# A change to a kernel

A Trainium2 kernel in raw Bass. Each change is traced through the code before it is run; then its result is given, and at the end why.

## The inputs

From the reference program:

~~~python
D_MODEL = 2048
BATCH = 1
SEQ = 256
DEPTH = 1
DEC_BATCH = 8
DEC_SEQ = 1
PAST_LEN = 2048
PAGE_SIZE = 128
HEAD_DIM = 128
HEADS_PER_GROUP = 4
ATT_GROUPS = ((128, 1), (512, 4), (2048, 16))
N_ATT_GROUPS = len(ATT_GROUPS)
N_ATT_HEADS = N_ATT_GROUPS * HEADS_PER_GROUP
ATT_WIDTH = N_ATT_HEADS * HEAD_DIM
ATT_OUT_WIDTH = HEADS_PER_GROUP * HEAD_DIM
ATT_SCALE = HEAD_DIM ** -0.5
ROPE_THETA = 10000.0
QBLOCK = 128
SSM_WIDTH = D_MODEL // 2
SSM_GROUP = 16
SSM_GROUPS = SSM_WIDTH // SSM_GROUP
SSM_STATE = 64
D_FF = ((8 * D_MODEL // 3 + 127) // 128) * 128
IN_WIDTH = 3 * ATT_WIDTH + SSM_WIDTH + 2 * D_MODEL
RMS_EPS = 1e-6
kernel_name = "dilated_attn_s5_gated_macaron_step"
~~~

The reference program's inputs, by name, type and shape:

~~~text
x_prompt: float32 [1, 256, 2048]
x_sample: float32 [8, 1, 2048]
cache_kv_w128: float32 [1, 8, 2, 128, 4, 128]
cache_kv_w512: float32 [1, 8, 2, 512, 4, 128]
cache_kv_w2048: float32 [1, 8, 2, 2048, 4, 128]
state_ssm_re: float32 [1, 8, 64, 64]
state_ssm_im: float32 [1, 8, 64, 64]
ffn1_norm: float32 [1, 2048]
ffn1_w_gate: float32 [1, 2048, 5504]
ffn1_w_up: float32 [1, 2048, 5504]
ffn1_w_down: float32 [1, 5504, 2048]
mix_norm: float32 [1, 2048]
w_in: float32 [1, 2048, 9728]
q_norm: float32 [1, 12, 128]
k_norm: float32 [1, 12, 128]
ssm_lambda_re: float32 [1, 64, 64]
ssm_lambda_im: float32 [1, 64, 64]
ssm_log_dt: float32 [1, 64]
ssm_b_re: float32 [1, 64, 64, 16]
ssm_b_im: float32 [1, 64, 64, 16]
ssm_c_re: float32 [1, 64, 16, 64]
ssm_c_im: float32 [1, 64, 16, 64]
ssm_d: float32 [1, 1024]
glu_w: float32 [1, 1024, 1024]
glu_b: float32 [1, 1024]
w_attn_branch: float32 [1, 512, 2048]
w_ssm_branch: float32 [1, 1024, 2048]
w_out: float32 [1, 2048, 2048]
ffn2_norm: float32 [1, 2048]
ffn2_w_gate: float32 [1, 2048, 5504]
ffn2_w_up: float32 [1, 2048, 5504]
ffn2_w_down: float32 [1, 5504, 2048]
~~~

## The kernel

This version passes the check below. Parts that the changes do not touch are left out, as marked.

~~~python
import numpy as np
import concourse.bass as bass
from concourse import mybir
D = 2048
P = 128
KD = D // P
NT = 256
NS = 8
T = NT + NS
FF = 5504
HD = 128
NSLOT = 4
GROUPS = ((128, 1), (512, 4), (2048, 16))
NG = len(GROUPS)
NH = NG * NSLOT
# ... lines 16 to 22 left out
UOFF = 3 * NH * HD
# ... lines 24 to 45 left out
V_NORM, V_HEAD, V_GLU, NV = (0, 16, 32), 48, 72, 80
# ... lines 47 to 107 left out
def build_layer(nc, A, O):
# ... lines 109 to 118 left out
    def tile(name, shape, dt=f32, at=None):
        if at is None:
            at = region(4 * int(np.prod(shape[1:])))
        return nc.alloc_sbuf_tensor_at(name, shape, dt, offset=at)
# ... lines 123 to 133 left out
    rstd = tile("rstd", [P, T])
    sd = tile("sd", [P, T])
    ident, mean_w, head_w, ones = (tile(n, [P, P]) for n in ("ident", "mean_w", "head_w", "ones"))
    vec = tile("vec", [P, NV])
    small = tile("small", [P, 4])
    eps_t, halfpi_t = small[:, 0:1], small[:, 1:2]
    RX = region(CH)
    x_t = tile("x_t", [P, KD, T], f32, RX)
    u4, att_v, qb1 = tiles(RX, CH, ("u4", [P, NTILE, NS + NB + NS]),
                           ("att_v", [P, NSLOT, T]),
                           ("qb1", [P, NSLOT * HD]))
    RG = region(2 * CH)
    xg_hi, xg_lo = tiles(RG, 2 * CH, ("xg_hi", [P, KD, T], f32r), ("xg_lo", [P, KD, T], f32r))
    s_hi, s_lo, zs_v = tiles(RG, 2 * CH, ("s_hi", [P, SC, T], f32r), ("s_lo", [P, SC, T], f32r), ("zs_v", [P, SC, T]))
    y_rows = tile("y_rows", [P, 3, D], f32, RG)
    RA = region(2 * CH)
    act_hi, act_lo = tiles(RA, 2 * CH, ("act_hi", [P, KD, T], f32r), ("act_lo", [P, KD, T], f32r))
    x_rows = tile("x_rows", [P, 3, D], f32, RA)
    gates = tile("gates", [P, 2 * KD, T], f32, RA)
    masks, probs, probs_t, dec_p, dec_diag = tiles(
        RA + CH, CH, ("masks", [P, NG * (P + NT)]), ("probs", [P, NG * (P + NT)]),
        ("probs_t", [P, 9, P]), ("dec_p", [NS * NSLOT, NG * P + NG]), ("dec_diag", [NS * NSLOT, NG, NS * NSLOT]))
    RT = region(5 * 8 * T)
    gate_v, up_v, silu_v, hid_v, sq_v = tiles(RT, 40 * T, *((n, [P, 2, T]) for n in ("gate_v", "up_v", "silu_v", "hid_v", "sq_v")))
    prod = [tile(f"prod{k}", [P, NSLOT, HD], f32, RT + 8 * T * (k + 1)) for k in range(2)]
    sv = tile("sv", [P, 2, 4 * NB], f32, RT + 24 * T)
    squares_v = [sq_v, hid_v]
    att_hi, att_lo = tiles(RT + 8 * T, 32 * T, ("att_hi", [P, NSLOT, T], f32r), ("att_lo", [P, NSLOT, T], f32r))
    RQ = region(8 * T)
# ... lines 163 to 169 stand in the diff
                      ("v_tok", [P, 2, NH * HD]))
    tab0, tab1, z_out, d_tmp, z_in, xs, p_tmp = tiles(
        RM, QKV, ("tab0", [P, TB]), ("tab1", [P, TB]), ("z_out", [P, 2, 4 * NB]), ("d_tmp", [P, 2, 4 * NB]), ("z_in", [P, 2, 4 * NB]),
        ("xs", [P, 2, 4, NS + 1 + NB]), ("p_tmp", [P, 2, 4 * NB]))
    tab = [tab0, tab1]
    zs_hi, zs_lo, yt_v = tiles(RM, QKV, ("zs_hi", [P, SC, T], f32r), ("zs_lo", [P, SC, T], f32r), ("yt_v", [P, SC, T]))
    RR = region(4 * (SC * T + 2 * T + 2 * 512 + 512))
    RRN = top[0] - RR
    u_t, cs, k_rows, s_rows = tiles(RR, RRN, ("u_t", [P, SC, T]), ("cs", [P, 2, T]), ("k_rows", [P, 2, 512]), ("s_rows", [P, 512]))
    ku = [tile(f"ku{k}", [P, NSLOT * HD], f32, RR + 2048 * k) for k in range(4)]
    vu = [tile(f"vu{k}", [P, NSLOT * HD], f32, RR + 2048 * k) for k in range(6)]
    xnew, xtmp, st_rows = tiles(RR, RRN, ("xnew", [P, 2, 256]), ("xtmp", [P, 3, 256]), ("st_rows", [P, 6, P]))
    em_tab, ctmp, b_in, c_in = tiles(RM, top[0] - RM, ("em_tab", [P, 3, NTILE, NB]),
                                           ("ctmp", [P, 2, NTILE, NB // 2]), ("b_in", [P, 2, NTILE, 16]),
                                           ("c_in", [P, 2, SC, 64]))
    prm, pw, npowi, wf, scr = tiles(RM + 40960, top[0] - RM - 40960, ("prm", [P, 4 * NTILE]), ("pw", [P, 2, NTILE, LAGS]),
                                   ("npowi", [P, NTILE, LAGS]), ("wf", [P, 2, NTILE, STEP]), ("scr", [P, 26, NTILE]))
    vec_rows, prm_rows, log_dt, x0_rows = tiles(RM, 4096, ("vec_rows", [P, P]), ("prm_rows", [P, P]), ("log_dt", [P, 2]),
                                                ("x0_rows", [P, 2, 2, P]))
    BASE2 = 4 * (2 * NTILE * NB + NTILE * NB + 2 * NTILE * NB // 2)
    pre, bb_t, ca5, kbig, ca_tmp, im_tmp, c_exp, c_t, b_tmp = tiles(
        RM, BASE2, ("pre", [P, 2, 4, STEP, 2, 16]), ("bb_t", [P, 1024]), ("ca5", [P, 4, 2, LAGS * 32]), ("kbig", [P, 4, P]),
        ("ca_tmp", [P, 2, 4, LAGS * 32]), ("im_tmp", [P, 2, 4, LAGS * 32]),
        ("c_exp", [P, 2, 2, 64]), ("c_t", [P, 2, 4, 32]), ("b_tmp", [P, 2, 4, STEP, 16]))
    x0_t = tile("x0_t", [P, 2, NS, NTILE])
    s_new = tile("s_new", [P, 2, NTILE, NS])
    x_fin = tile("x_fin", [P, 2, NTILE])
    sc_dec = tile("sc_dec", [P, NG, NS, NSLOT])
    kq = tile("kq", [P, NG, NS, NSLOT])
    v_new = tile("v_new", [P, NG, NS, NSLOT])
    qk_new = tile("qk_new", [P, 2, NG, NS, NSLOT])
    pt_dec = tile("pt_dec", [P, NG, NS * NSLOT])
    att_new = tile("att_new", [P, NG, NS * NSLOT])
    stat = tile("stat", [P, 16])
    a_t = tile("a_t", [P, 2, NTILE])
    gm = tile("gm", [P, 2])
    pa = nc.alloc_psum_tensor("pa", [P, 4, 512], f32)
    pb = nc.alloc_psum_tensor("pb", [P, 4, 512], f32)
    ssm_tab = nc.dram_tensor("ssm_tab", [SC, P, TB], f32).ap()
    q_dram = nc.dram_tensor("q_dram", [NG * NS, NSLOT * HD], f32).ap()
    kv_dram = nc.dram_tensor("kv_dram", [2, NG, NS, NSLOT * HD], f32).ap()
    x_dram = nc.dram_tensor("x_dram", [P, KD * T], f32).ap()
    def sems(names):
        return [nc.alloc_semaphore(n) for n in names.split()]
    slab_loaded = [nc.alloc_semaphore(f"slab_loaded{k}") for k in range(RING)]
    hi_ready, lo_ready, slab_used, evacuated = sems("hi_ready lo_ready slab_used evacuated")
    const_ready, samples_loaded, vec_loaded, vec_t, vec_ready, rows_t, x_ready = sems(
        "const_ready samples_loaded vec_loaded vec_t vec_ready rows_t x_ready")
    rows_loaded = [nc.alloc_semaphore(f"rows_loaded{k}") for k in range(4)]
    sq_ready, ssq_ready, ssq_zero, xhi_ready, xlo_ready = sems("sq_ready ssq_ready ssq_zero xhi_ready xlo_ready")
    mean_ready, sd_ready, rstd_ready = sems("mean_ready sd_ready rstd_ready")
    gate_ready, silu_ready, hid_ready, acthi_ready, actlo_ready = sems("gate_ready silu_ready hid_ready acthi_ready actlo_ready")
    par_loaded, dt_loaded, dt_rows, prm_t, prm_ready, dt_ready = sems("par_loaded dt_loaded dt_rows prm_t prm_ready dt_ready")
    angles_ready, trig_ready, den_ready, inv_ready, step_done = sems("angles_ready trig_ready den_ready inv_ready step_done")
    tab_stored, e_stored, b_loaded, pre_ready, bb_done, bbt_ready, ca_ready, ca_im_ready, k_done, kbig_ready = sems(
# ... lines 225 to 232 stand in the diff
    qb_loaded = [nc.alloc_semaphore(f"qb_loaded{k}") for k in range(2)]
    vu_loaded = [nc.alloc_semaphore(f"vu_loaded{k}") for k in range(2)]
    prod_ready, sc_ready, kq_ready, ds_done, dmax_ready, dexp_ready, dec_step, diag_ready, dt_done, dec_ready = sems(
        "prod_ready sc_ready kq_ready ds_done dmax_ready dexp_ready dec_step diag_ready dt_done dec_ready")
    vs_ready, v_step, v_sum_ready, pv_done, pv_read = sems("vs_ready v_step v_sum_ready pv_done pv_read")
    s_done, sm_ready, sm_step, nmax_ready, exp_ready, inv_sum, pn_ready, p_t, pt_ready, att_done, att_read = sems(
        "s_done sm_ready sm_step nmax_ready exp_ready inv_sum pn_ready p_t pt_ready att_done att_read")
    tab_loaded = [nc.alloc_semaphore(f"tab_loaded{k}") for k in range(2)]
    xs_zero, su_done, sv_ready, zr_ready, zi_step, zr_step, scan_ready, xi_ready, xr_ready, y_done, y_read = sems(
        "xs_zero su_done sv_ready zr_ready zi_step zr_step scan_ready xi_ready xr_ready y_done y_read")
    yt_loaded, yl_loaded, gelu_ready, zhi_ready, zlo_ready, sgl_ready, shi_ready, slo_ready = sems(
        "yt_loaded yl_loaded gelu_ready zhi_ready zlo_ready sgl_ready shi_ready slo_ready")
    xnew_step, st_t, st_rows_ready = sems("xnew_step st_t st_rows_ready")
    att_hi_ready, att_lo_ready, sig_ready, prod_s, m_ready, x_back = sems("att_hi_ready att_lo_ready sig_ready prod_s m_ready x_back")
    yt_ready, yrow_ready, stored = sems("yt_ready yrow_ready stored")
    def q_end(name):
        return PH[name].slab0 + PH[name].iters * PH[name].slabs
# ... lines 250 to 257 stand in the diff
    new_caches = [O["kv128_s"][0], O["kv512_s"][0], O["kv2048_s"][0]]
    prompt_kv = [O["kv128_p"][0, 0], O["kv512_p"][0, 0], O["kv2048_p"][0, 0]]
    UNIT_LOAD, UNIT_USE = 17, 13
    UNITS = [(g, b) for g in range(NG) for b in range(NS)]
    E0, M0 = TB_E, TB_M
    block = nc.Block()
    with block:
        @block.sync
        def _(sync):
            n_stored = [0]
            def put(ph, i, j, src, kt=KS, mt=256):
                slot, turn, n = ph.slab(i, j)
                if not below(n, RING):
                    sync.wait_ge(lo_ready, n - (RING - 1))
                dst = raw[:, slot, 0:kt, :]
                if mt == P:
                    dst = raw[:, slot, :, :].rearrange("p a (b m) -> p (a b) m", b=2)
                sync.dma_start(dst, src.rearrange("(k p) m -> p k m", p=P)).then_inc(slab_loaded[slot], 16)
            def cols(w, row, rows, col, width=256):
                return w[row:row + rows, bass.ds(col, width)]
            def shift(g, row, rows, times=1):
                src = caches[g][:, :, bass.ds(row + 1, rows)].rearrange("b t n h d -> (b t) n (h d)")
                dst = new_caches[g][:, :, bass.ds(row, rows)].rearrange("b t n h d -> (b t) n (h d)")
                sync.dma_start(dst, src).then_inc(stored, 16)
                n_stored[0] += 16 * times
            def x_columns(k):
                part = slice(k * D // 4, (k + 1) * D // 4)
                sync.dma_start(x_rows[:, 0:2, part], A["x_prompt"][0].rearrange("(b p) d -> p b d", p=P)[:, :, part]).then_inc(rows_loaded[k], 16)
            def peeled(ph, peel, body):
# ... lines 287 to 326 left out
            for name, col0 in (("u", UOFF), ("q", 0), ("k", NH * HD), ("v", 2 * NH * HD), ("gates_a", GOFF)):
                ph = PH[name]
                for i in range(ph.iters):
                    for j in range(4):
# ... lines 331 to 357 left out
                        if 0 <= v_slab - UNIT_LOAD < len(UNITS):
                            n = v_slab - UNIT_LOAD
                            g, b = UNITS[n]
                            if n == 0:
                                sync.wait_ge(u4_loaded, 16 * 24)
                                sync.wait_ge(rows_stored, QK_STORED)
                                sync.wait_ge(qk_ready, 2 * NH)
# ... lines 365 to 376 left out
            def gates_b(i, ph=PH["gates_b"]):
                for j in range(8):
                    put(ph, i, j, cols(w_in, 512 * (j % 4), 512, GOFF + D + i * 512 + 256 * (j // 4)))
                    if j in (1, 5):
                        h = j // 4
                        if below(i, 1):
                            if h == 0:
                                sync.wait_ge(prod_ready, len(UNITS))
                                sync.wait_ge(qk_ready, 2 * NH)
# ... lines 386 to 439 left out
        def _(act):
# ... lines 441 to 448 left out
            def split_x(c, odd, cnt, gain0, ready, count):
# ... lines 450 to 452 left out
                for u in range(2):
                    ins = act.activation(xg_hi[:, bass.ds(2 * c + u, 1), :], x_t[:, bass.ds(2 * c + u, 1), :],
                                         ACT.Copy, scale=vec[:, bass.ds(gain0 + 2 * c + u, 1)])
                ins.then_inc(xhi_ready, 1)
                act.activation(squares_v[odd][:], x_t[:, bass.ds(2 * c, 2), :], ACT.Square).then_inc(sq_ready, 1)
            def first_hi(c):
                act.wait_ge(rows_t, c + 1)
                for u in range(2):
                    k = 2 * c + u
                    ins = act.activation(xg_hi[:, k:k + 1, :], pb[:, k:k + 1, 0:T], ACT.Copy, scale=vec[:, k:k + 1])
# ... lines 463 to 468 left out
            def root(r):
                act.wait_ge(mean_ready, r + 1)
                act.activation(sd[:], pb[:, 0, 0:T], ACT.Sqrt, bias=eps_t).then_inc(sd_ready, 1)
            def ssm_params(i, j):
                if i == 1 and j == 2:
                    act.wait_ge(prm_t, 1)
                    act.activation(vec[:, KD:NV], pb[:, 1, P + KD:P + NV], ACT.Copy).then_inc(prm_ready, 1)
# ... lines 476 to 497 left out
            def ffn(f):
                names = [f"up{f}0", f"down{f}0", f"up{f}1", f"down{f}1", f"up{f}2", f"single{f}", f"down{f}2"]
                for nm in names:
# ... lines 501 to 514 left out
                    def up(i):
                        h, tile0 = HID0[nm] + i, 10 if w == 1 else 2 * i
                        for j in range(ph.slabs):
                            split_hi(ph, i, j + LEAD)
                            first = nm == "up00" and below(i, 1)
                            if first and j < 2:
                                for c in (2 * j + 4, 2 * j + 5):
                                    split_x(c, c % 2, c, V_NORM[0], x_ready, c + 1)
                            if first and 2 <= j < 5:
                                more_loads(2 * j - 2)
                                more_loads(2 * j - 1)
                            if j == (4 if first else 1) and below(i, 1) and nm in ("up00", "up10"):
                                root(2 * f)
                            if below(i, 2) and nm == "up00":
                                ssm_params(i, j)
                            if j == (6 if first else half - 1):
                                act.wait_ge(gate_ready, h + 1)
                                act.activation(silu_v[:, 0:w], gate_v[:, 0:w], ACT.Silu).then_inc(silu_ready, 1)
                            if nm == "up01":
                                store_table(i, j)
                            if nm == "up01" and j == 4:
                                act.wait_ge(bb_done, i + 1)
                                if not below(i, 1):
                                    act.wait_ge(tab_stored, 48 * i)
                                    act.wait_ge(k_done, i)
                                act.activation(bb_t[:], pb[:, 0:2, :].rearrange("p a b -> p (a b)"), ACT.Copy)
                                act.activation(c_t[:].rearrange("p a b c -> p (a b c)"), pb[:, 2, 0:256], ACT.Copy).then_inc(bbt_ready, 1)
                            if j == ph.slabs - 1:
                                act.wait_ge(hid_ready, h + 1)
                                act.activation(act_hi[:, bass.ds(tile0, w), :], hid_v[:, 0:w], ACT.Copy).then_inc(acthi_ready, 1)
                    loop(act, ph, up, 2 if nm == "up00" else 1 if nm in ("up10", "up01") else 0)
                    if nm == "up01":
                        store_table(SC, 1)
            def head_sq_root(x, j):
# ... lines 549 to 564 stand in the diff
                        if e >= 12:
                            act.activation(v_tok[:, :, 256 * (e - 12):256 * (e - 11)], rows, ACT.Copy).then_inc(rows_ready, 1)
                            continue
                        if e % 2 == 0 and e > 6:
                            act.wait_ge(rows_stored, 8 * (e - 6))
                        t0 = 1 if e < 8 else 0
                        act.activation(k_rows[:, t0:2, c0:c0 + 256], rows[:, t0:2], ACT.Copy).then_inc(rows_ready, 1)
                if (x, j) == (14, 0):
                    act.wait_ge(qk_ready, 2 * NH)
                    for kv in range(2):
                        for g in range(NG):
                            n = kv * NH + g * NSLOT
                            ins = act.activation(qk_new[:, kv, g], qk[:, n:n + NSLOT, NT:T].rearrange("p h b -> p b h"), ACT.Copy)
                    ins.then_inc(qk_new_ready, 1)
                if (x, j) == (14, 1):
                    act.wait_ge(samples_t, 1)
                    act.activation(s_rows[0:SAMPLES, 0:2 * HD], pb[0:SAMPLES, 3, 0:2 * HD], ACT.Copy).then_inc(samples_ready, 1)
                if (x, j) == (18, 2):
                    act.wait_ge(samples_t, 2)
                    act.activation(s_rows[0:SAMPLES, 2 * HD:3 * HD], pb[0:SAMPLES, 3, 0:HD], ACT.Copy).then_inc(samples_ready, 1)
            def attention(i, j):
                h = i // 2
                if i % 2 == 0 and j == 1:
                    act.wait_ge(nmax_ready, h + 1)
                    act.activation(probs[:, 0:NG * P], probs[:, 0:NG * P], ACT.Exp, bias=stat[:, 2:3], accum_out=stat[:, 4:5])
                    act.activation(probs[:, NG * P:], probs[:, NG * P:], ACT.Exp, bias=stat[:, 3:4], accum_out=stat[:, 5:6]).then_inc(exp_ready, 1)
                if i % 2 == 0 and j == 3:
                    act.wait_ge(inv_sum, h + 1)
                    act.activation(probs[:, 0:NG * P], probs[:, 0:NG * P], ACT.Copy, scale=stat[:, 6:7])
# ... lines 594 to 601 left out
                if i == 5 and j == 0:
                    act.wait_ge(dmax_ready, 1)
                    act.activation(dec_p[:], pb[0:32, 3, 0:NG * P + NG], ACT.Exp, bias=stat[0:32, 9:10], scale=SCALE,
# ... lines 605 to 667 left out
            act.activation(small[:, 2:3], eps_t, ACT.Copy)
# ... lines 669 to 709 left out
            def glu(i, ph=PH["glu"]):
                for j in range(4):
                    split_hi(ph, i, j + LEAD)
                    if j % 2 == 1:
# ... lines 714 to 717 left out
                        for u in range(2):
                            ins = act.activation(gate_v[:, u], pa[:, 2 * ph.banks(i, g) + u, 0:T], ACT.Sigmoid,
                                                 bias=vec[:, V_GLU + 2 * c + u:V_GLU + 2 * c + u + 1])
                        ins.then_inc(sgl_ready, 1)
                        act.wait_ge(evacuated, ph.group(i, g) + 1)
                        act.activation(s_hi[:, 2 * c:2 * c + 2], up_v[:], ACT.Copy).then_inc(shi_ready, 1)
# ... lines 724 to 750 left out
        def _(dve):
# ... lines 752 to 757 left out
            def split_x(c, cnt, gain0):
                dve.wait_ge(xhi_ready, cnt + 1)
                for u in range(2):
                    k = 2 * c + u
                    ins = dve.scalar_tensor_tensor(xg_lo[:, bass.ds(k, 1), :], x_t[:, bass.ds(k, 1), :],
                                                   vec[:, bass.ds(gain0 + k, 1)], xg_hi[:, bass.ds(k, 1), :].bitcast(f32),
                                                   ALU.mult, ALU.subtract)
                ins.then_inc(xlo_ready, 1)
            def first_lo(c):
                dve.wait_ge(xhi_ready, c + 1)
                for u in range(2):
                    k = 2 * c + u
                    ins = dve.scalar_tensor_tensor(xg_lo[:, k:k + 1, :], pb[:, k:k + 1, 0:T], vec[:, k:k + 1],
# ... lines 771 to 779 left out
            def root(r):
                dve.wait_ge(sd_ready, r + 1)
                dve.reciprocal(rstd[:], sd[:]).then_inc(rstd_ready, 1)
# ... lines 783 to 822 left out
            def ffn(f):
                for nm in [f"up{f}0", f"down{f}0", f"up{f}1", f"down{f}1", f"up{f}2", f"single{f}", f"down{f}2"]:
# ... lines 825 to 842 left out
                    def up(i):
                        h, a, tile0 = HID0[nm] + i, ACT0[nm] + i, 10 if w == 1 else 2 * i
                        first = nm == "up00" and below(i, 1)
                        for j in range(ph.slabs):
# ... lines 847 to 859 left out
                            if nm == "up00" and not below(i, 1) and below(i, 2) and j == 7:
                                dve.wait_ge(den_ready, 1)
                                dve.reciprocal(scr[:, 12], scr[:, 11]).then_inc(inv_ready, 1)
                            if nm == "up01":
                                ssm_table(i, j)
                            if j == (6 if first else half - 1):
                                b = 2 * ph.banks(i, 0)
                                dve.wait_ge(slab_used, ph.slab(i, j)[2] + 1)
                                dve.tensor_tensor(gate_v[:, 0:w], pa[:, b:b + w, 0:T], rstd[:, None, :].to_broadcast([P, w, T]),
                                                  ALU.mult).then_inc(gate_ready, 1)
                                dve.wait_ge(gate_ready, h + 1)
                                dve.sem_inc(evacuated, 1)
                            if j == ph.slabs - 1:
                                times_rstd(up_v[:, 0:w], ph, i, 1, j, w).then_inc(evacuated, 1)
                                dve.wait_ge(evacuated, ph.group(i, 1) + 1)
                                dve.wait_ge(silu_ready, h + 1)
                                dve.tensor_tensor(hid_v[:, 0:w], silu_v[:, 0:w], up_v[:, 0:w], ALU.mult).then_inc(hid_ready, 1)
                                dve.wait_ge(acthi_ready, a + 1)
                                dve.tensor_tensor(act_lo[:, bass.ds(tile0, w), :], hid_v[:, 0:w],
                                                  act_hi[:, bass.ds(tile0, w), :].bitcast(f32), ALU.subtract).then_inc(actlo_ready, 1)
                    loop(dve, ph, up, 2 if nm == "up00" else 1 if nm in ("up10", "up01") else 0)
            def permuted(ap):
                return ap[:, :, 0:NT].rearrange("p u (c s) -> p u s c", s=STEP)
            def u_out(ph, i):
                b = 2 * ph.banks(i, 0)
                dve.wait_ge(slab_used, ph.slab(i, 3)[2] + 1)
                if i == 0:
                    dve.wait_ge(tab_stored, 16 * 3 * SC)
                    dve.wait_ge(e_stored, 16 * SC)
                dst = u_t[:, 2 * i:2 * i + 2, 0:NT].rearrange("p u (s c) -> p u s c", s=STEP)
                dve.tensor_tensor(dst, permuted(pa[:, b:b + 2, :]),
                                  rstd[:, None, 0:NT].to_broadcast([P, 2, NT]).rearrange("p u (c s) -> p u s c", s=STEP), ALU.mult)
                dve.tensor_tensor(u_t[:, 2 * i:2 * i + 2, NT:T], pa[:, b:b + 2, NT:T],
# ... lines 893 to 906 stand in the diff
                    dve.wait_ge(s_done, h + 1)
                    if h:
                        dve.wait_ge(p_t, h)
                    n0 = NG * P
                    dve.scalar_tensor_tensor(probs[:, 0:n0], pb[:, 0, 0:n0], SCALE, masks[:, 0:n0], ALU.mult, ALU.add)
                    dve.scalar_tensor_tensor(probs[:, n0:], pb[:, 1:3, :].rearrange("p a b -> p (a b)")[:, 0:NG * NT], SCALE,
                                             masks[:, n0:], ALU.mult, ALU.add).then_inc(sm_ready, 1)
                    dve.wait_ge(sm_ready, h + 1)
                    dve.tensor_reduce(stat[:, 0:1], probs[:, 0:n0], AX.X, ALU.max)
                    dve.tensor_reduce(stat[:, 1:2], probs[:, n0:], AX.X, ALU.max).then_inc(sm_step, 1)
                    dve.wait_ge(sm_step, h + 1)
                    dve.tensor_scalar(stat[:, 2:4], stat[:, 0:2], -1.0, None, ALU.mult).then_inc(nmax_ready, 1)
                if i % 2 == 0 and j == 2:
                    dve.wait_ge(exp_ready, h + 1)
                    dve.reciprocal(stat[:, 6:8], stat[:, 4:6]).then_inc(inv_sum, 1)
            dstep = Chain(dve, dec_step)
            def decode(i, j):
                n = NG * P
                if (i, j) == (4, 3):
                    dve.wait_ge(ds_done, 1)
                    dstep(dve.tensor_reduce(stat[0:32, 8:9], pb[0:32, 3, 0:n + NG], AX.X, ALU.max))
                    dve.tensor_scalar(stat[0:32, 9:10], stat[0:32, 8:9], -SCALE, None, ALU.mult).then_inc(dmax_ready, 1)
                if (i, j) == (5, 1):
                    dve.wait_ge(dexp_ready, 1)
                    dstep(dve.reciprocal(stat[0:32, 11:12], stat[0:32, 10:11]))
                    dstep(dve.tensor_scalar(dec_p[:], dec_p[:], stat[0:32, 11:12], None, ALU.mult))
                    for g in range(NG):
                        ins = dve.tensor_scalar(dec_diag[:, g, :], ident[0:32, 0:32], dec_p[:, n + g:n + g + 1], None, ALU.mult)
                    ins.then_inc(diag_ready, 1)
# ... lines 936 to 987 left out
                    if j % 4 == 3:
                        g = j // 4
                        if below(i, 1) and g == 0:
                            dve.wait_ge(att_done, NSLOT)
                        times_rstd(gates[:, bass.ds(KD + 4 * i + 2 * g, 2), :], ph, i, g, j).then_inc(evacuated, 1)
            dve.memset(eps_t, EPS)
            dve.memset(head_w[:], 1.0 / HD)
            dve.memset(ones[:], 1.0)
            dve.memset(mean_w[:], 1.0 / D).then_inc(const_ready, 1)
            dve.wait_ge(vec_t, 1)
            dve.tensor_copy(vec[:, 0:KD], pb[:, 3, 0:KD]).then_inc(vec_ready, 1)
            dve.wait_ge(vec_ready, 1)
            for c in range(2):
                first_lo(c)
                split_lo(PH["up00"], 0, c)
            split_lo(PH["up00"], 0, 2)
            x_out(2)
            x_out(3)
            split_x(2, 2, V_NORM[0])
            split_x(3, 3, V_NORM[0])
            ffn(0)
            for name in ("u", "q", "k", "v", "gates_a"):
                ph = PH[name]
                for i in range(ph.iters):
                    x = XQ.get(name, -99) + i
                    for j in range(4):
                        split_lo(ph, i, j + LEAD)
                        if name == "u" and i == 0 and j == 1:
                            root(1)
# ... lines 1017 to 1024 stand in the diff
                            dve.wait_ge(prod_ready, n + 1)
                            dve.tensor_reduce(sc_dec[:, g, b, :], prod[n % 2][:], AX.X, ALU.add).then_inc(sc_ready, 1)
                        if j == 3 and name == "u":
                            u_out(ph, i)
                        elif j == 3 and name == "gates_a":
                            times_rstd(gates[:, 2 * i:2 * i + 2, :], ph, i, 0, j).then_inc(evacuated, 1)
                        elif j == 3:
                            if 1 <= x <= NH:
                                dve.wait_ge(t1_ready, 2 * x)
                            elif x > NH:
                                dve.wait_ge(heads_t, x - 6)
                            times_rstd(gate_v[:], ph, i, 0, j).then_inc(evacuated, 1)
                            if name == "v":
                                dve.wait_ge(evacuated, pair_group(x) + 1)
                                dve.tensor_copy(v_new[:, i // 2, :, 2 * (i % 2):2 * (i % 2) + 2].rearrange("p b h -> p h b"), gate_v[:, :, NT:T]).then_inc(v_new_ready, 1)
            loop(dve, PH["gates_b"], gates_b, 1, 1)
            ph = PH["attn_branch"]
            for i in range(2):
                for g in range(4):
                    split_lo(ph, i, g + LEAD)
                    c, b = 4 * i + g, 2 * ph.banks(i, g)
                    dve.wait_ge(slab_used, ph.slab(i, g)[2] + 1)
                    dve.wait_ge(sig_ready, c + 1)
                    dve.tensor_tensor(gates[:, 2 * c:2 * c + 2, :], pa[:, b:b + 2, 0:T], gates[:, 2 * c:2 * c + 2, :],
                                      ALU.mult).then_inc(evacuated, 1)
                    if i == 1 and g >= 2:
                        half = slice(4 * g - 8, 4 * g - 4)
                        dve.wait_ge(zhi_ready, g - 1)
                        dve.tensor_tensor(zs_lo[:, half], zs_v[:, half], zs_hi[:, half].bitcast(f32), ALU.subtract).then_inc(zlo_ready, 1)
            ph = PH["glu"]
            for i in range(2):
                for j in range(4):
                    split_lo(ph, i, j + LEAD)
                    if j % 2 == 1:
# ... lines 1059 to 1062 left out
                        dve.tensor_tensor(up_v[:], zs_v[:, 2 * c:2 * c + 2], gate_v[:], ALU.mult).then_inc(evacuated, 1)
                        dve.wait_ge(shi_ready, c + 1)
                        dve.tensor_tensor(s_lo[:, 2 * c:2 * c + 2], up_v[:], s_hi[:, 2 * c:2 * c + 2].bitcast(f32),
# ... lines 1066 to 1070 left out
            def ssm_branch(i, ph=PH["ssm_branch"]):
                for j in range(4):
# ... lines 1073 to 1075 left out
                    if j % 2 == 1:
# ... lines 1077 to 1082 left out
                        dve.tensor_tensor(up_v[:, :, 0:NT].rearrange("p u (c s) -> p u s c", s=STEP),
                                          pa[:, b:b + 2, 0:NT].rearrange("p u (s c) -> p u s c", s=STEP),
                                          sig[:, :, 0:NT].rearrange("p u (c s) -> p u s c", s=STEP), ALU.mult).then_inc(prod_s, 1)
                        dve.tensor_tensor(up_v[:, :, NT:T], pa[:, b:b + 2, NT:T], sig[:, :, NT:T], ALU.mult).then_inc(evacuated, 1)
# ... lines 1087 to 1090 left out
                        dve.tensor_tensor(hid_v[:], up_v[:], gates[:, bass.ds(2 * c, 2), :], ALU.add).then_inc(m_ready, 1)
# ... lines 1092 to 1104 left out
        def _(pe):
# ... lines 1106 to 1197 left out
            def ffn(f):
                xn = 2 * f
                for nm in [f"up{f}0", f"down{f}0", f"up{f}1", f"down{f}1", f"up{f}2", f"single{f}", f"down{f}2"]:
# ... lines 1201 to 1218 left out
                            slot, turn, n = ph.slab(0, j)
                            pe.wait_ge(lo_ready, n + 1)
                            for kk in range(8):
                                k = kh * 8 + kk
                                ins = tile_products(pa[:, 2 * ph.banks(0, g), 0:T], slot, kk // 2, 0, xg_hi[:, k, :], xg_lo[:, k, :],
                                                    k == 0, k == KD - 1, m0=P * (kk % 2))
                            ins.then_inc(slab_used, 1)
                    else:
                        def up(i):
                            first = nm == "up00" and below(i, 1)
                            for j in range(8):
                                g, s = (j % 2, j // 2) if first else (j // 4, j % 4)
                                if s == 0:
                                    open_group(ph, i, g)
                                if g == 0:
                                    pe.wait_ge(xlo_ready, 8 * xn + 2 * s + (1 if first and j == 0 else 2))
                                if first and j == 0:
                                    first_products(ph)
                                else:
                                    slab_products(ph, i, j, g, xg_hi, xg_lo, KS * s, KS, s == 0, s == 3)
                                if first and j < 3:
                                    turn_in(2 * j + 2)
                                    turn_in(2 * j + 3)
                                if j == (5 if first else 2) and below(i, 1) and nm in ("up00", "up10"):
                                    mean_square(xn)
                                if nm == "up00" and below(i, 2):
                                    ssm_setup(i, j)
                                if nm == "up01":
                                    ssm_table(i, j)
# ... lines 1248 to 1260 stand in the diff
                            pe.wait_ge(evacuated, pair_group(e) + 1)
                        if e > 6:
                            pe.wait_ge(rows_ready, e - 6)
                        if e == 17:
                            pe.wait_ge(sm_ready, 1)
                        for u in range(2):
                            src = qk[:, 2 * e + u, :] if e < 12 else gate_v[:, u, :]
                            for t in range(1 if e in (6, 7) else 0, 2):
                                ins = pe.transpose(pb[:, 2, 256 * t + P * u:256 * t + P * (u + 1)], src[:, t * P:(t + 1) * P], ident[:])
                        ins.then_inc(heads_t, 1)
                if (x, j) == (14, 1):
                    pe.wait_ge(qk_new_ready, 1)
                    for kv in range(2):
                        ins = pe.transpose(pb[0:SAMPLES, 3, kv * HD:(kv + 1) * HD], qk_new[:, kv].rearrange("p g b h -> p (g b h)"), ident[:])
                    ins.then_inc(samples_t, 1)
                if (x, j) == (18, 2):
                    pe.wait_ge(v_new_ready, 6)
                    pe.wait_ge(samples_ready, 1)
                    pe.transpose(pb[0:SAMPLES, 3, 0:HD], v_new[:].rearrange("p g b h -> p (g b h)"), ident[:]).then_inc(samples_t, 1)
            def attention(i, j):
                h = i // 2
                if i % 2 == 0 and j == 0:
                    pe.wait_ge(qk_ready, 2 * NH)
                    pe.wait_ge(*((rows_ready, 11) if h == 0 else (pt_ready, h)))
                    for g in range(NG):
                        q, k = qk[:, NSLOT * g + h, :], qk[:, NH + NSLOT * g + h, :]
                        pe.matmul(pb[:, 0, g * P:(g + 1) * P], q[:, 0:P], k[:, 0:P], start=True, stop=True)
                        ins = pe.matmul(pb[:, 1 + g // 2, (g % 2) * NT:(g % 2 + 1) * NT], q[:, P:NT], k[:, 0:NT], start=True, stop=True)
                    ins.then_inc(s_done, 1)
                if i % 2 == 1 and j == 0:
                    pe.wait_ge(pn_ready, h + 1)
                    if h == 0:
                        pe.wait_ge(rows_ready, 12)
# ... lines 1294 to 1312 left out
            def decode(i, j):
                if (i, j) == (4, 2):
# ... lines 1315 to 1319 left out
                    for g in range(NG):
                        ins = pe.matmul(pb[0:32, 3, NG * P + g:NG * P + g + 1], kq[:, g].rearrange("p b h -> p (b h)"), ones[:, 0:1],
                                        start=True, stop=True)
                    ins.then_inc(ds_done, 1)
                if (i, j) == (6, 2):
# ... lines 1325 to 1328 left out
                    pe.matmul(pb[:, 3, P:P + 96], ones[0:32, :], dec_diag[:].rearrange("p a b -> p (a b)"),
                              start=True, stop=True).then_inc(dt_done, 1)
            def gates_b(i, ph=PH["gates_b"]):
                for j in range(8):
# ... lines 1333 to 1363 left out
                        ins.then_inc(su_done, 1)
                    if j in (2, 6):
                        h = j // 4
                        k = 2 * i + h
                        pe.wait_ge(v_sum_ready, k + 1)
                        if below(i, 1) and h == 0:
                            pe.wait_ge(att_read, NSLOT)
                        else:
                            pe.wait_ge(pv_read, k)
                        for hh in range(NSLOT):
                            ins = pe.matmul(pb[:, 3, hh:hh + 1], vu[3 * h][:, hh * HD:(hh + 1) * HD], ones[:, 0:1],
                                            start=True, stop=True)
                        ins.then_inc(pv_done, 1)
            pe.wait_ge(const_ready, 2)
            pe.wait_ge(vec_loaded, 16)
            pe.transpose(pb[:, 3, 0:KD], vec_rows[0:KD, :], ident[0:KD, 0:KD]).then_inc(vec_t, 1)
            for c in range(2):
                turn_in(c)
            ffn(0)
            for name in ("u", "q", "k", "v", "gates_a"):
                ph = PH[name]
                for i in range(ph.iters):
                    x = XQ.get(name, -99) + i
                    open_group(ph, i, 0)
                    for j in range(4):
                        if name == "u":
                            pe.wait_ge(xlo_ready, 8 + 2 * j + 2)
                        slab_products(ph, i, j, 0, xg_hi, xg_lo, KS * j, KS, j == 0, j == 3)
                        if name == "u" and i == 0 and j == 2:
# ... lines 1393 to 1398 stand in the diff
                            decode(i, j)
            loop(pe, PH["gates_b"], gates_b, 1, 1)
            ph = PH["attn_branch"]
            pe.wait_ge(att_lo_ready, 1)
            for i in range(2):
                for g in range(4):
                    open_group(ph, i, g)
                    slab_products(ph, i, g, g, att_hi, att_lo, 0, KS, True, True)
            ph = PH["glu"]
            for i in range(2):
                for j in range(4):
                    if j % 2 == 0:
                        open_group(ph, i, j // 2)
                    pe.wait_ge(zlo_ready, j % 2 + 1)
                    slab_products(ph, i, j, j // 2, zs_hi, zs_lo, KS * (j % 2), KS, j % 2 == 0, j % 2 == 1)
                    if (i, j) == (0, 2):
                        pe.wait_ge(xnew_step, 8)
                        for ri in range(2):
                            for blk in range(2):
                                m = 2 * ri + blk
                                pe.transpose(pb[:, 0, m * P:(m + 1) * P], xnew[:, ri, blk * P:(blk + 1) * P], ident[:])
                        for ri in range(2):
                            ins = pe.transpose(pb[0:32, 1, ri * P:(ri + 1) * P], x_fin[:, ri, :], ident[:])
                        ins.then_inc(st_t, 1)
            def ssm_branch(i, ph=PH["ssm_branch"]):
                for j in range(4):
                    if j % 2 == 0:
                        open_group(ph, i, j // 2)
                    if below(i, 1):
# ... lines 1428 to 1441 left out
        def _(pool):
# ... lines 1443 to 1577 left out
            def heads(x):
                for u in range(2):
                    n = 2 * x + u
                    pool.wait_ge(t1_ready, n + 1)
                    if n:
                        pool.wait_ge(qk_ready, n)
                    for k, (to, frm) in enumerate(((0, 64), (64, 0))):
                        pool.tensor_tensor(silu_v[to:to + 64, u], up_v[frm:frm + 64, u], cs[frm:frm + 64, 1], ALU.mult).then_inc(rot_ready, 1)
                        pool.wait_ge(rot_ready, 2 * n + k + 1)
                    pool.tensor_tensor(qk[:, n], up_v[:, u], cs[:, 0], ALU.mult).then_inc(cos_ready, 1)
                    pool.wait_ge(cos_ready, n + 1)
                    pool.tensor_tensor(qk[:, n], qk[:, n], silu_v[:, u], ALU.add).then_inc(qk_ready, 1)
            def store_prompt(kv, g):
                pool.wait_ge(rows_ready, 6 * kv + 2 * g + 2)
# ... lines 1592 to 1603 left out
            for x in range(NH):
# ... lines 1605 to 1617 left out
            q_s = qk[:, 0:NH, NT:T].rearrange("p (g h) b -> p g b h", g=NG)
            k_s = qk[:, NH:2 * NH, NT:T].rearrange("p (g h) b -> p g b h", g=NG)
# ... lines 1620 to 1694 left out
~~~

## The check

Each version is built for the chip and then run in the instruction-level simulator with its race detector on. The run must end, and the outputs must be finite and agree with the reference within bounds. A version can fail by a data race, a semaphore race, a deadlock, NaN or inf, wrong values, a read of memory that it has not written, or a refusal by the build. The simulator fills memory that was never written with NaN and refuses most reads of bytes that still belong to an earlier tile.

## Change 1, to the kernel above

~~~diff
--- before.py
+++ after.py
@@ -163,7 +163,8 @@
     ssq = tile("ssq", [P, 2, T], f32, RQ)
     qb0 = tile("qb0", [P, NSLOT * HD], f32, RT + 32 * T)
     qb = [qb0, qb1]
-    head_sd = tile("head_sd", [P, 2, T], f32, RQ)
+    head_sd = tile("head_sd", [P, 2 * T // 4], f32, RQ)
+    QT = T // 4
     QKV = 4 * (2 * NH * T + 2 * NH * HD)
     RM = region(QKV)
     qk, v_tok = tiles(RM, QKV, ("qk", [P, 2 * NH, T]),
@@ -225,8 +226,8 @@
         "tab_stored e_stored b_loaded pre_ready bb_done bbt_ready ca_ready ca_im_ready k_done kbig_ready")
     ca_step, k_step = sems("ca_step k_step")
     u_ready, u4_zero, u4_loaded, spilled, const_loaded = sems("u_ready u4_zero u4_loaded spilled const_loaded")
-    head_sq, stat_done, head_sd_ready, head_inv, t1_ready, rot_ready, cos_ready, qk_ready = sems(
-        "head_sq stat_done head_sd_ready head_inv t1_ready rot_ready cos_ready qk_ready")
+    head_sq, stat_done, head_sd_ready, head_inv, inv_wide, t1_ready, rot_ready, cos_ready, qk_ready = sems(
+        "head_sq stat_done head_sd_ready head_inv inv_wide t1_ready rot_ready cos_ready qk_ready")
     heads_t, rows_ready, rows_stored, v_new_ready, samples_t, samples_ready, qk_new_ready = sems(
         "heads_t rows_ready rows_stored v_new_ready samples_t samples_ready qk_new_ready")
     ku_loaded = [nc.alloc_semaphore(f"ku_loaded{k}") for k in range(4)]
@@ -250,8 +251,8 @@
     XQ = {"q": 0, "k": 6, "v": 12, "gates_a": 18}
     def pair_group(x):
         return PH["q"].group0 + x
-    def turned_pairs(x):
-        return [x - 2] * (6 <= x - 2 < 12) + [x - 1] * (12 <= x - 1 < 18)
+    def turned_pairs(x, j):
+        return [x - 3] * (j == 1 and 6 <= x - 3 < 12) + [x - 1] * (j == 2 and 12 <= x - 1 < 18)
     K_STORED, QK_STORED, ROWS_STORED = 48, 80, 144
     SAMPLES = NG * NS * NSLOT
     caches = [A["cache_kv_w128"][0], A["cache_kv_w512"][0], A["cache_kv_w2048"][0]]
@@ -549,16 +550,16 @@
                 if j == 1 and 1 <= x <= NH:
                     act.wait_ge(stat_done, x)
                     if x >= 2:
-                        act.wait_ge(t1_ready, 2 * (x - 1))
-                    act.activation(head_sd[:], pb[:, 0:2, 0:T], ACT.Sqrt, bias=eps_t).then_inc(head_sd_ready, 1)
+                        act.wait_ge(inv_wide, x - 1)
+                    act.activation(head_sd[:], pb[:, 0, 0:2 * QT], ACT.Sqrt, bias=eps_t).then_inc(head_sd_ready, 1)
                 if j == 3 and x < NH:
                     act.wait_ge(evacuated, pair_group(x) + 1)
                     if x:
                         act.wait_ge(stat_done, x)
                     act.activation(sq_v[:], gate_v[:], ACT.Square).then_inc(head_sq, 1)
             def head_rows(x, j):
-                if j == 3:
-                    for e in turned_pairs(x):
+                if j in (1, 2):
+                    for e in turned_pairs(x, j):
                         c0 = 256 * (e % 2)
                         act.wait_ge(heads_t, e - 5)
                         rows = pb[:, 2, :].rearrange("p (a b) -> p a b", a=2)
@@ -893,14 +894,17 @@
                                   rstd[:, None, NT:T].to_broadcast([P, 2, NS]), ALU.mult).then_inc(u_ready, 1)
                 dve.wait_ge(u_ready, i + 1)
                 dve.sem_inc(evacuated, 1)
-            def head(x, u):
+            def head_inverse(x):
                 dve.wait_ge(head_sd_ready, x + 1)
-                dve.reciprocal(head_sd[:, u], head_sd[:, u]).then_inc(head_inv, 1)
-                dve.wait_ge(head_inv, 2 * x + u + 1)
-                if x and u == 0:
+                dve.reciprocal(head_sd[:], head_sd[:]).then_inc(head_inv, 1)
+            def head(x):
+                dve.wait_ge(inv_wide, x + 1)
+                if x:
                     dve.wait_ge(qk_ready, 2 * x)
-                dve.scalar_tensor_tensor(up_v[:, u], gate_v[:, u], vec[:, V_HEAD + 2 * x + u:V_HEAD + 2 * x + u + 1],
-                                         head_sd[:, u], ALU.mult, ALU.mult).then_inc(t1_ready, 1)
+                for u in range(2):
+                    dve.scalar_tensor_tensor(up_v[:, u].rearrange("p (q c) -> p q c", q=4), gate_v[:, u].rearrange("p (q c) -> p q c", q=4),
+                                             vec[:, V_HEAD + 2 * x + u:V_HEAD + 2 * x + u + 1], pb[:, :, QT * u:QT * u + QT],
+                                             ALU.mult, ALU.mult).then_inc(t1_ready, 1)
             def attention(i, j):
                 h = i // 2
                 if i % 2 == 0 and j == 0:
@@ -1017,8 +1021,10 @@
                         if name == "gates_a":
                             attention(i, j)
                             decode(i, j)
-                        if j >= 2 and 1 <= x <= NH:
-                            head(x - 1, j - 2)
+                        if j == 2 and 1 <= x <= NH:
+                            head_inverse(x - 1)
+                        if j == 3 and 1 <= x <= NH:
+                            head(x - 1)
                         n = ph.slab0 + 4 * i + j - PH["v"].slab0 - UNIT_USE
                         if 0 <= n < len(UNITS):
                             g, b = UNITS[n]
@@ -1248,13 +1254,22 @@
                         loop(pe, ph, up, 2 if nm == "up00" else 1 if nm in ("up10", "up01") else 0)
             def head_stats(x):
                 pe.wait_ge(head_sq, x)
-                pe.wait_ge(*((sd_ready, 2) if x == 1 else (head_sd_ready, x - 1)))
+                pe.wait_ge(*((sd_ready, 2) if x == 1 else (t1_ready, 2 * (x - 1))))
                 for u in range(2):
-                    ins = pe.matmul(pb[:, u, 0:T], head_w[:], sq_v[:, u, :], start=True, stop=True)
+                    for q in range(4):
+                        ins = pe.matmul(pb[32 * q:32 * q + 32, 0, QT * u:QT * u + QT], head_w[:, 0:32], sq_v[:, u, QT * q:QT * q + QT],
+                                        start=True, stop=True)
                 ins.then_inc(stat_done, 1)
+            def inverse_to_all(x):
+                pe.wait_ge(head_inv, x)
+                if x >= 9:
+                    pe.wait_ge(rows_ready, x - 8)
+                for q in range(4):
+                    ins = pe.matmul(pb[:, q, 0:2 * QT], ones[32 * q:32 * q + 1, :], head_sd[32 * q:32 * q + 1, :], start=True, stop=True)
+                ins.then_inc(inv_wide, 1)
             def heads_to_rows(x, j):
-                if j == 3:
-                    for e in turned_pairs(x):
+                if j in (1, 2):
+                    for e in turned_pairs(x, j):
                         if e < 12:
                             pe.wait_ge(qk_ready, 2 * e + 2)
                         else:
@@ -1393,6 +1408,8 @@
                             mean_square(1)
                         if j == 1 and 1 <= x <= NH:
                             head_stats(x)
+                        if j == 2 and 1 <= x <= NH:
+                            inverse_to_all(x)
                         heads_to_rows(x, j)
                         if name == "gates_a":
                             attention(i, j)
~~~

### Trace

1. The hunks in order.
 - Allocation: `head_sd` shrinks from [P,2,T] to [P,132] in RQ, and `QT` = 66.
 - Semaphores: `inv_wide` is added.
 - `turned_pairs(x, j)`: e = x-3 at j=1 for 6..11, and e = x-1 at j=2 for 12..17.
 - ACT: the Sqrt reads `pb[:, 0, 0:132]` after `inv_wide`, and `head_rows` moves to j 1 and 2.
 - DVE: `head_inverse` at j=2, then `head` at j=3 reading all four banks of `pb`.
 - PE: `head_stats` writes four 32-partition strips of bank 0, `inverse_to_all` writes banks 0 to 3, and `heads_to_rows` moves to j 1 and 2.

2. Layout of the statistics. Strip q takes `sq_v[:, u, 66q:66q+66]` against `head_w[:, 0:32]`, so partition 32q+r, column 66u+c holds the mean square of token 66q+c of head u. For q=3 the tokens are 198..263, and T is 264. All 128 partitions of columns 0:132 are written before the Sqrt reads them. Each matmul is a single-shot group, so a cleared bit costs nothing, and the output starts 0/32/64/96 are the column-tile starts the Trainium skill names on its TensorE page. The layout is sound.

3. Broadcast. `ones[32q:32q+1, :]` against `head_sd[32q:32q+1, :]` has K=1 at row start 32q and writes `pb[:, q, 0:132]`. Could different row tiles collide in one bank? The skill's PSUM page warns of that, but each q has its own bank. `head` reads `pb[:, :, 66u:66u+66]` as [P,4,66], matching the "(q c)" view of `gate_v` and `up_v`. One PSUM tensor input and one SBUF tensor input is legal on VectorE. Closed.

4. Semaphore chain at x=1. Stats raise `stat_done` to 1, ACT raises `head_sd_ready` to 1, and `head_inverse(0)` raises `head_inv` to 1. `inverse_to_all(1)` waits for 1 and raises `inv_wide` to 1, and `head(0)` raises `t1_ready` to 2. At x=2 the stats wait for `t1_ready` 2, so bank 0 has been read. ACT waits for `inv_wide` 1 before overwriting `head_sd`. At x=12 the stats wait for 22, which is `head(10)` at DVE (11,3), already issued earlier. No cycle lies in this chain.

5. Bank 2 is now shared between the broadcast and the transposes. At x=9, e=6 is transposed at j=1 after `head_stats(9)` has waited for `t1_ready` 16, so `head(7)` has read the bank. `inverse_to_all(9)` waits for `rows_ready` 1, so ACT has copied e=6. At x=12, e=9 and `rows_ready` 4 agree likewise. These trips close.

6. At x=13 there is no `head_stats`. The transposes of e=10 wait for `qk_ready` 22 and `rows_ready` 4. `head(11)` at DVE (12,3) also waits for `qk_ready` 22 (`2 * x`, x=11) and reads bank 2. Does another wait order them? Slabs 0, 1 and 2 are split before the loop, which fits LEAD = 3, so slab (13,1) is split at DVE (12,2), ahead of `head(11)`. `open_group` is left out, but the first `up00` opens two groups before evacuating either, so it need not wait for pair 12. No printed line orders this pair; it is a possible race on bank 2.

7. Does the order of e still match the counts? The old function gave x=8: 6, and so on to x=12: 10, x=13: 11 then 12, x=14: 13. The sequence was 6, 7, ..., 17. The new one gives:
 - x=9 j=1: 6
 - x=12 j=1: 9
 - x=13 j=1: 10
 - x=13 j=2: 12
 - x=14 j=1: 11
 - x=14 j=2: 13

 Pair 12 now comes before pair 11. The waits are counted from e: PE has `pe.wait_ge(rows_ready, e - 6)` for e > 6, and ACT has `act.wait_ge(heads_t, e - 5)`.

8. Values at the swap. After (13,1), PE has transposed 6, 7, 8, 9, 10, so `heads_t` is 5. ACT has copied the same five, so `rows_ready` is 5. At (13,2), e=12, PE passes the evacuated wait for `pair_group(12) + 1` and then needs `rows_ready` 6. The sixth increment can come only from another pair copied by ACT. ACT at (13,2) also takes e=12 and needs `heads_t` 7, which stands at 5.

9. Can another engine break this? The printed increments of `rows_ready` are the two in `head_rows`, and the printed increment of `heads_t` is the one in `heads_to_rows`. Pair 11 is issued at x=14 j=1, behind the blocked instruction on both queues. DVE at (13,3) also needs `heads_t, x - 6` = 7, and it stops there at the latest. PE and ACT therefore wait for each other on every schedule.

10. Could the earlier trips block first? At x=10, e=7 needs `qk_ready` 16 and `rows_ready` 1, both supplied by x=9 and pool pair 7. ACT for e=8 needs `rows_stored` 16; the calls of `store_prompt` are left out, but pair 7 is copied at (10,1) before that. Nothing printed blocks earlier.

11. Weighing. The bank 2 overlap between e=10 and `head(11)` is real on paper but depends on how the two engines meet. The inversion of pairs 11 and 12 is certain: PE waits for `rows_ready` 6 with 5 available, while ACT waits for `heads_t` 7 with 5. The forecast is a hang at x=13, j=2, with the possible race as the second candidate.

Verdict before the run: it deadlocks (chance of passing: 3 in 100).

### Result

The version failed with a data race.

~~~text
PsumBankConflict: PSUM bank conflict (core 0): PE WRITE(pb) and the earlier DVE READ(pb) both use PSUM bank 6, partitions 0-31, and nothing orders them: the earlier instruction is DVE instruction #634 and engine PE is only synchronized with DVE instructions through #631.
Prior Instruction I-5971 : DVE TensorScalarPtr out=[dt.float32@up_v_80_set+264:[[528, 128], [1, 264]]] in=[dt.float32@gate_v_79_set+264:[[528, 128], [1, 264]], dt.float32@vec_58_set+71:[[80, 128], [1, 1]], dt.float32@pb_set+66:[[2048, 128], [512, 4], [1, 66]]] op0=AluOpType.mult reverse0=False op1=AluOpType.mult reverse1=False apply_transpose=False is_tensor_scalar_addr=False is_scalar_tensor_tensor=True is_tensor_tensor_scan=False negate_second_output=False  update:S[t1_ready]++1
Current Instruction I-11680 :  PE Matmult wait:S[rows_ready]>=4 out=[dt.float32@pb_set+1024:[[2048, 128], [1, 128]]] in=[dt.float32@ident_54_set:[[128, 128], [1, 128]], dt.float32@qk_92_set+5280:[[6336, 128], [1, 128]]] start_tensor_calc=True stop_tensor_calc=True is_transpose=True tile_size=(128, 128) tile_position=(0, 0) 
~~~

## Trying a fix

Step 6 found it: the PE write is pair 10's transpose, waiting `rows_ready` 4; DVE #634 is `head(11)`, u=1; bank 6 is bank 2 of `pb`. The transpose needs `t1_ready` 24. Steps 7 to 9's inversion remains, so pair 11 must precede pair 12.

~~~diff
--- before.py
+++ after.py
@@ -253,5 +253,5 @@
         return PH["q"].group0 + x
     def turned_pairs(x, j):
-        return [x - 3] * (j == 1 and 6 <= x - 3 < 12) + [x - 1] * (j == 2 and 12 <= x - 1 < 18)
+        return [x - 3] * (j == 1 and 6 <= x - 3 < 11) + [x - 2] * (j == 2 and x - 2 == 11) + [x - 1] * (j == 2 and 12 <= x - 1 < 18)
     K_STORED, QK_STORED, ROWS_STORED = 48, 80, 144
     SAMPLES = NG * NS * NSLOT
@@ -1272,4 +1272,5 @@
                     for e in turned_pairs(x, j):
                         if e < 12:
+                            pe.wait_ge(t1_ready, 2 * (x - 1))
                             pe.wait_ge(qk_ready, 2 * e + 2)
                         else:
~~~

At x=13 the new wait is for `t1_ready` 24, raised by `head(11)` at DVE (12,3), which needs only `inv_wide` 12 and `qk_ready` 22. Pairs 11 and 12 then follow in order at (13,2), so `rows_ready` 6 and `heads_t` 7 are reachable before DVE (13,3). The risk is an unseen wait in the Pool loop, or a lower-level fault in the strip matmuls' values; both look small. Chance of passing: 86 in 100.

The patched version passed the check.

The run confirms that the wait for `t1_ready` 24 orders the pair on bank 2, and that with pair 11 ahead of pair 12 the program ends; no run tested either hunk alone, and the patched version was not run on a chip. It cures. At x=9 to 12 the wait repeats that of `head_stats(x)`. The wait could also stand before the call `heads_to_rows(x, j)`, but only under a guard such as `(x, j) == (13, 1)`: without one it would ask for `t1_ready` 26 at x=14, and the printed increments end at 24.

## Why change 1 failed

The deciding rule, from the PSUM page of the Trainium skill, is to semaphore-guard PSUM by bank × quadrant. Before change 1 `head` read `head_sd` in SBUF, so the transposes could not touch its operand. A chip would be harmed if the two overlap: that page has a TensorE write beside a VectorE read raise `PSUM_COLLISION`, with wrong data read. An early transpose also overwrites the inverses. No chip run shows it.

The trace in hindsight. Step 6 holds: it found the exact pair and the shared `qk_ready` 22, and with `open_group` left out "a possible race" was a fair word. Step 11 went wrong: it ranked the hang first because the overlap "depends on how the two engines meet", so the verdict named the wrong failure. It was not checked that a race detector needs only missing order. Nor was position weighed: the transpose of e=10 is issued at (13,1), before the blocked e=12 at (13,2), so the conflict is met first in PE's own queue.

The hang in steps 7 to 9 holds on the printed lines, but no run showed it, since the conflict stopped the simulation first. The patched version removes it too: at x=13 `turned_pairs` gives 10 at j=1, then 11 and 12 at j=2.

To carry over. When an operand moves into PSUM banks that another engine also reads or writes, check every trip, and above all those after a guard ends, where a wait that ordered them may be gone; and rank an unordered pair under a race detector by where it is issued, not by timing.
